# A change to a kernel

A Trainium2 kernel in raw Bass. Each change is traced through the code before it is run; then its result is given, and at the end why.

## The inputs

From the reference program:

~~~python
D_MODEL = 1024
BATCH = 1
SEQ = 256
DEPTH = 2
N_MIXERS = 2
N_EVEN = (DEPTH + 1) // 2
N_ODD = DEPTH // 2
NORM_EPS = 1e-6
RWKV_HEAD_DIM = 64
RWKV_HEADS = D_MODEL // RWKV_HEAD_DIM
LORA_DECAY = 64
LORA_AAA = 64
LORA_MV = 32
LORA_GATE = 160
LNX_EPS = 64e-5
N_SHIFT_MIX = 6
S5_GROUP = 16
S5_GROUPS = D_MODEL // S5_GROUP
S5_STATE = 64
S5_DT_MIN = 1e-3
S5_DT_MAX = 1e-1
S5_EIG_MAX = -1e-4
D_FF = 2816
N_EXPERTS = 8
TOP_K = 2
D_EXPERT = 3584
MOE_BLOCK = 256
kernel_name = 'rwkv7_s5_moe_hybrid'
~~~

## The kernel

This version passes the check below. Parts that the changes do not touch are left out, as marked.

~~~python
from contextlib import ExitStack
import math
import numpy as np
import concourse.bass as bass
from concourse import mybir
F32 = mybir.dt.float32
I32 = mybir.dt.int32
U32 = mybir.dt.uint32
ALU = mybir.AluOpType
ACT = mybir.ActivationFunctionType
F32R = mybir.dt.float32r
AX_X = mybir.AxisListType.X
P = 128
D = 1024
T = 256
KC = D // P
HEADS, HD = 16, 64
FF, FE, NEXP = 2816, 3584, 8
STATES = 64
CH = 64
# ... lines 21 to 26 left out
NGLU = 8
NRING = 4
# ... lines 29 to 32 left out
NQ = 4
# ... lines 34 to 40 stand in the diff
          "k_k", "k_a", "r_k", "ln_w", "ln_b", "s5_d", "glu_a", "glu_b"]
C_ID, C_ONE, C_HEAD, C_M2, C_EYE, C_LVL = 0, 128, 256, 384, 512, 576
C_CUM = C_LVL + LEVELS * CH
C_IOTA = C_CUM + 128
C_TOK = C_IOTA + 128
C_E8 = C_TOK + 256
C_RST = C_E8 + 8
C_HSEL = C_RST + 512
C_SPR = C_HSEL + 64
C_END = C_SPR + 256
# ... lines 51 to 73 left out
def build(nc, xT, prm_d, con_d, wsq, wffn, wglu, wmoe, lora1_d, lora2_d, s5p_d, s5b_d, s5c_d, rout_d, out_d):
    with ExitStack() as ctx:
        base = 16512
        usable = 229368
        def at(name, shape, dt, off_kb=None, off=None):
            o = base + (int(off_kb * 1024) if off is None else off)
            n = int(np.prod(shape[1:])) * 4
            assert o + n <= usable, (name, o, n)
            return nc.alloc_sbuf_tensor_at(name, shape, dt, offset=o)
        names = {}
        def S(name):
            if name not in names:
                names[name] = ctx.enter_context(nc.semaphore(name))
            return names[name]
        RING = at("RING", [P, NRING, NARROW], F32, 0)
        RLO = at("RLO", [P, NRING, NARROW], F32R, 0)
        RHI = at("RHI", [P, 2, NARROW], F32R, 32)
# ... lines 91 to 96 left out
        CON = at("CON", [P, C_END], F32, 80)
# ... lines 98 to 133 left out
        AR = at("AR", [P, KC, 2, 2, 2, CH], F32, r(64))
        WC = at("WC", [P, KC, 4], F32, off=r(116) * 1024)
# ... lines 136 to 155 left out
        WOH = [at(f"WOH{n}", [P, NARROW], F32R, o) for n, o in enumerate((48, r(104)))]
# ... lines 157 to 163 left out
        BK = [CW[:, STEP], CW[:, 0], BK2[:, :, :, :]]
# ... lines 165 to 186 left out
        S5P = at("S5P", [P, 3, 32], F32, r(112))
# ... lines 188 to 218 stand in the diff
        head_ones = CON[:, C_HEAD:C_HEAD + P]
        def prm(name, j=None):
            o = PARAMS.index(name) * KC
            if j is None:
                return PRM[:, o:o + KC].unsqueeze(2).to_broadcast([P, KC, T])
# ... lines 224 to 226 left out
        def flat(ap):
            return ap.rearrange("p a b -> p (a b)")
        def item(n):
            return RING[:, n % NRING, :], S(f"f_in{n % NRING}"), 16 * (n // NRING + 1)
        def glu_in(t):
            if t < NRING:
# ... lines 233 to 246 stand in the diff
        RG_AT = (None, 0, 2, 1)
        G_BANK = (5, 6, 7, 3)
        W_BANK = (6, 0, 1, 2)
        SUM_BANK = (7, 7, 3, 0, 4)
        SPREAD_BANK = {0: 3, 1: 3, 2: 4, 4: 0}
# ... lines 252 to 255 left out
        def spread_scale(n, chunks):
            first = SPREAD_BANK[n]
            return PS[:, first:first + 4, 0:QT].unsqueeze(1).to_broadcast([P, chunks, 4, QT])
        halves = (slice(0, KC // 2), slice(KC // 2, KC))
        block = ctx.enter_context(nc.Block())
        def chain(eng, name):
            count = [0]
            def link(ins):
                count[0] += 1
                ins.then_inc(S(name), 1)
                eng.wait_ge(S(name), count[0])
            return link
        @block.sync
        def _(sp):
# ... lines 270 to 281 left out
            for n in range(NRING, NSQ):
                sp.wait_ge(S("used"), n - NRING + 1)
                load(n, wsq[ORDER[n]])
            for t in range(NFFN):
                if t < 2:
                    sp.wait_ge(S("used"), 13 + t)
                else:
                    sp.wait_ge(S("f_alo"), 2 * (t - 1))
                sp.dma_start(FRA[:, t % 2, :], wffn[t][:, 0:NARROW]).then_inc(S(f"fa_in{t % 2}"), 16)
                if t < 2:
                    sp.wait_ge(S("used"), 15)
                else:
                    sp.wait_ge(S("f_blo"), t - 1)
                sp.dma_start(FRB[:, t % 2, :], wffn[t][:, NARROW:WIDE]).then_inc(S(f"fb_in{t % 2}"), 16)
            sp.wait_ge(S("used"), NSQ + NFFN)
            for t in range(NGLU):
# ... lines 298 to 327 stand in the diff
                pair = slice(2 * g, 2 * g + 2)
                sp.wait_ge(S("n_out"), 24 + 2 * (g + 1))
                sp.dma_start(out_d[:, pair, :], HN[:, pair, :]).then_inc(S("out_sent"), 16)
            sp.wait_ge(S("out_sent"), 16 * NG)
        @block.scalar
        def _(act):
            def square(n, sq, chunks):
                act.activation(flat(sq[:, chunks, :]), flat(HT[:, chunks, :]), ACT.Square).then_inc(S("sq"), 1)
            def root(n):
                act.wait_ge(S("n_var"), SUMMED[n])
                act.activation(NT[:, 0:QT], NT[:, 0:QT], ACT.Sqrt).then_inc(S("n_std"), 1)
            act.wait_ge(S("padded"), 1)
            act.activation(NT[:, 0:1], ONE0[:, 0:1], ACT.Sqrt)
            for n, h in enumerate(halves):
                act.wait_ge(S(f"x_in{n}"), 16)
                square(0, XX, h)
            act.wait_ge(S("const_in"), 16)
            for j in range(KC):
                if j == KC // 2:
                    root(0)
                act.activation(HNP[:, j, 1:T + 1], HT[:, j, :], ACT.Copy, scale=prm("mix0", j)).then_inc(S("x_gain"), 1)
# ... lines 349 to 545 left out
            for t in range(NFFN):
# ... lines 547 to 552 left out
                act.activation(FHH[:, t % 2, :], FHF[:, t % 2, :], ACT.Copy).then_inc(S("f_hh"), 1)
# ... lines 554 to 564 left out
            root(2)
# ... lines 566 to 588 stand in the diff
            act.wait_ge(S("t_rstd"), 1)
            for b in range(2):
                act.wait_ge(S("xt_ps"), b + 1)
                act.activation(XTOK[:, b, :], flat(PS[:, 1 + 3 * b:3 + 3 * b, :]), ACT.Copy, scale=RT[:, b, 13, 0:1])\
# ... lines 593 to 649 stand in the diff
            root(4)
        @block.tensor
        def _(pe):
            def norm_part(n, sq, part, start, stop, per=1):
                pe.wait_ge(S("sq"), (0, 2, 6, 10, 17)[n] + part + 1)
                one = ONE0[:, :] if n == 0 else ones
                for k in range(part * per, part * per + per):
                    for q in range(4):
                        mm = pe.matmul(PS[32 * q:32 * q + 32, SUM_BANK[n], 0:QT], one[:, 0:32], sq[:, k, q * QT:(q + 1) * QT],
# ... lines 659 to 1107 left out
            for g in range(NG):
# ... lines 1109 to 1115 stand in the diff
                    if part == 0 or cc == 0:
                        pe.wait_ge(S("n_out"), 16 + (c + 1 if part == 0 else KC))
                    for m in range(2):
                        for i in range(STEP):
                            for q in range(NQ):
                                first = m * T + cc * CHUNKS
                                mm = pe.matmul(PS[:, 4 * part + q, first:first + CHUNKS], BBT[STEP - 1 - i][strip(q), m, c, :],
                                               by_step(HN[strip(q), c, :])[:, :, i], start=i == 0, stop=i == STEP - 1,
                                               tile_position=(32 * q, 0), skip_group_check=True)
                                if cc == 3 and m == 1 and i == STEP - 1:
                                    mm.then_inc(S("bu_ps"), 1)
            def taps(part):
                for c in range(4 * part, 4 * part + 4):
                    pe.wait_ge(S("s_lin"), c // 2 + 1)
                    for d in range(STEP):
                        for q in range(NQ):
                            out = by_step(PS[strip(q), c // 2, c % 2 * T:(c % 2 + 1) * T])
                            pe.matmul(out[:, :, d:STEP], TAP[c // 4][strip(q), c % 4, d, :],
                                      by_step(HN[strip(q), c, :])[:, :, 0:STEP - d], start=c % 2 == 0 and d == 0, stop=False,
                                      tile_position=(32 * q, 32 * q), skip_group_check=True)
# ... lines 1136 to 1196 left out
            def turn_tokens(b, chunks):
                for k in chunks:
                    tr = pe.transpose(PS[:, 1 + 3 * b + k // 4, k % 4 * P:(k % 4 + 1) * P], HG[:, k, b * P:(b + 1) * P], ident)
# ... lines 1200 to 1202 left out
            route_part(NGLU - 1).then_inc(S("logits"), 1)
            square_part(NGLU - 1).then_inc(S("n_sum"), 1)
# ... lines 1205 to 1207 left out
            cum, m0, m1 = CON[:, C_CUM:C_CUM + P], RT[:, 0, 5, 0:8], RT[:, 1, 5, 0:8]
            pe.matmul(PS[:, 7, 0:16].rearrange("p (b e) -> p b e", b=2), cum, RT[:, :, 5, 0:8], start=True, stop=True,
                      skip_group_check=True)
# ... lines 1211 to 1266 stand in the diff
                    out = half(5 + n // 2 % 2, n % 2)
                    pe.matmul(out, OH[:, n * P:(n + 1) * P], SELT[:, :], start=True, stop=False)
# ... lines 1269 to 1291 stand in the diff
            pe.wait_ge(S("xt_sb"), 2)
            gather(0)
            pe.wait_ge(S("pos"), 1)
            block(0, True, False)
# ... lines 1296 to 1314 stand in the diff
                    mm = pe.matmul(out, OL[:, n * P:(n + 1) * P], SELT[:, :], start=False, stop=True)
                mm.then_inc(S("scat_ps"), 1)
            norm(4, SQE)
        @block.vector
        def _(dve):
            link = chain(dve, "dve_chain")
            tt, ts, stt = dve.tensor_tensor, dve.tensor_scalar, dve.scalar_tensor_tensor
            banks0, banks4 = flat(PS[:, 0:4, :]), flat(PS[:, 4:8, :])
            def scale_of_tokens(n):
                dve.wait_ge(S("n_sum"), SUMMED[n])
                ts(NT[:, 0:QT], PS[:, SUM_BANK[n], 0:QT], 1.0 / D, NORM_EPS, ALU.mult, ALU.add).then_inc(S("n_var"), 1)
# ... lines 1326 to 1704 left out
            for n in range(2 * NQ):
                if n < 2 * NQ - 1:
                    turn_by(n + 1)
# ... lines 1708 to 1723 stand in the diff
                dve.wait_ge(S("g_mul"), t + 1)
# ... lines 1725 to 1740 stand in the diff
                link(dve.max(RT[:, b, 1, 0:8], RT[:, b, 0, 0:8]))
            dve.wait_ge(S("n_sum"), SUMMED[3])
            ts(both(12, 1), PS[:, 3, 0:2].rearrange("p (b e) -> p b e", b=2), 1.0 / D, NORM_EPS, ALU.mult, ALU.add)\
# ... lines 1744 to 1757 left out
            link(stt(POS[:, :, 0:8], PS[:, 7, 0:16].rearrange("p (b e) -> p b e", b=2), 1.0, both(5), ALU.add, ALU.mult))
            def slots(col):
                for n in range(2):
                    ts(SEL[:, n, :], iota1, POS[:, n, bass.ds(col, 1)], None, ALU.is_equal).then_inc(S("sel"), 1)
# ... lines 1762 to 1771 stand in the diff
            link(tt(both(9, 1), both(8, 1), both(7, 1), ALU.mult))
# ... lines 1773 to 1867 stand in the diff
# ... lines 1868 to 1874 left out
        def _(pool):
# ... lines 1876 to 1904 left out
            for n in range(2 * NQ):
# ... lines 1906 to 1909 left out
                for x, trig in ((SPC, COS), (SPS, SIN)):
                    tt(x[:, :, :], SGS[:, v, :, :], trig[:, n:n + 1, :].to_broadcast([P, 2, T]), ALU.mult).then_inc(S("s_prod"), 1)
# ... lines 1912 to 1914 left out
                tt(PQ[:, q, 0, :], SPC[:, 0, :], SPS[:, 1, :], ALU.subtract).then_inc(S("s_prod"), 1)
# ... lines 1916 to 1922 stand in the diff
                tt(HN[:, h, :], HT[:, h, :], of_half, ALU.mult).then_inc(S("end_g"), 1)
def kernel(**inputs):
# ... lines 1925 to 1927 left out
    col = lambda v: v.reshape(KC, P).T
# ... lines 1929 to 1973 left out
~~~

## The check

Each version is built for the chip and then run in the instruction-level simulator with its race detector on. The run must end, and the outputs must be finite and agree with the reference within bounds. A version can fail by a data race, a semaphore race, a deadlock, NaN or inf, wrong values, a read of memory that it has not written, or a refusal by the build. The simulator fills memory that was never written with NaN and refuses most reads of bytes that still belong to an earlier tile.

## Change 1, to the kernel above

~~~diff
--- before.py
+++ after.py
@@ -34,7 +34,13 @@
 CHUNKS = T // STEP
 FM = FE // P
 NP = FM // 2
-PAIR_SLOT = (0, 1, 2, 3, 0, 1, 2, 0, 1, 2, 0, 1, 2, 3)
+SLOTS = 96
+STRIPS = SLOTS // 32
+GROUPS = FM * STRIPS // 4
+RA, RB = 7, 7
+LAG = 3
+MORE = 5
+GU_BANK = (0, 1, 4)
 WIDE, NARROW = 3 * D, 2 * D
 LEVELS = 6
 PARAMS = ["mix0", "mix1", "ffn0", "ffn1", "final", "mu0", "mu1", "mu2", "mu3", "mu4", "mu5", "w0", "a0",
@@ -188,31 +194,27 @@
         S5T = at("S5T", [P, 21, 32], F32, off=r(112) * 1024 + 384)
         DD = at("DD", [P, KC, 32], F32, off=r(115) * 1024 + 512)
         E32 = at("E32", [P, 32], F32, off=r(115) * 1024 + 384)
-        EXA = [at(f"EXA{n}", [P, 2, NARROW], F32, o) for n, o in enumerate((r(0), r(16), r(32), 0))]
-        EXB = [at(f"EXB{n}", [P, 2, D], F32, o) for n, o in enumerate((r(48), r(100), 16, r(64)))]
-        LOA = [at(f"LOA{n}", [P, 2, NARROW], F32R, o) for n, o in enumerate((r(0), r(16), r(32), 0))]
-        LOB = [at(f"LOB{n}", [P, 2, D], F32R, o) for n, o in enumerate((r(48), r(100), 16, r(64)))]
-        WH = at("WH", [P, 4, WIDE], F32R, 24)
-        SEL = at("SEL", [P, 2, P], F32, r(60))
-        SELT = at("SELT", [P, T], F32R, r(61))
-        MSG = at("MSG", [P, 2, P], F32, r(62))
-        MHF = at("MHF", [P, 2, P], F32, r(63))
-        XTOK = at("XTOK", [P, 2, D], F32, r(72))
-        XGH = at("XGH", [P, KC, P], F32R, r(80))
-        XGL = at("XGL", [P, KC, P], F32R, r(84))
-        MHH = at("MHH", [P, 2, P], F32R, r(88))
-        MHL = at("MHL", [P, 2, P], F32R, r(89))
-        OH = at("OH", [P, D], F32R, r(92))
-        OL = at("OL", [P, D], F32R, r(96))
-        SQE = at("SQE", [P, KC, T], F32, r(100))
+        EXA = [at(f"EXA{n}", [P, 2, NARROW], F32, o) for n, o in enumerate((r(0), r(16), r(32), 0, 16, 32, 48))]
+        EXB = [at(f"EXB{n}", [P, D], F32, o) for n, o in enumerate((r(48), r(52), r(72), r(76), r(96), r(100), 64))]
+        SEL = at("SEL", [P, 2, SLOTS], F32, r(70))
+        SELT = at("SELT", [SLOTS, T], F32R, r(71))
+        MSG = at("MSG", [P, P], F32, r(104))
+        MHF = at("MHF", [P, P], F32, off=r(104) * 1024 + 512)
+        MHT = at("MHT", [P, FM // 7 * SLOTS], F32, r(105))
+        XTOK = at("XTOK", [P, 2, D], F32, r(56))
+        XGT = at("XGT", [P, KC, SLOTS], F32, r(64))
+        OH = at("OH", [SLOTS, D], F32R, r(80))
+        OL = at("OL", [SLOTS, D], F32R, r(84))
+        OQ = at("OQ", [SLOTS, D // 4], F32, r(88))
+        SQE = at("SQE", [P, KC, T], F32, r(0))
         HG = at("HG", [P, KC, T], F32, r(80))
         RT = at("RT", [P, 2, 16, 16], F32, r(109))
-        POS = at("POS", [P, 2, 16], F32, r(111))
-        GAT = at("GAT", [P, 2, 16], F32, off=r(111) * 1024 + 128)
-        GSL = at("GSL", [P, 1], F32, off=r(111) * 1024 + 256)
-        GCOL = at("GCOL", [P, 2, 1], F32, off=r(111) * 1024 + 384)
-        META = at("META", [1, 24], I32, off=r(111) * 1024 + 416)
-        OV = at("OV", [P, 16, 8], F32, off=r(111) * 1024 + 512)
+        POS = at("POS", [P, 2, 24], F32, r(111))
+        GAT = at("GAT", [P, 2, 24], F32, off=r(111) * 1024 + 192)
+        GSL = at("GSL", [SLOTS, 1], F32, off=r(111) * 1024 + 384)
+        GCOL = at("GCOL", [P, 2, 1], F32, off=r(111) * 1024 + 416)
+        META = at("META", [1, 28], I32, off=r(111) * 1024 + 448)
+        OV = at("OV", [P, 14, 8], F32, off=r(111) * 1024 + 576)
         IDX = at("IDX", [P, 2, 8], U32, r(112))
         PS = ctx.enter_context(nc.psum_tensor("PS", [P, 8, 512], F32))
         ident, ones = CON[:, C_ID:C_ID + P], CON[:, C_ONE:C_ONE + P]
@@ -233,14 +235,16 @@
                 return S(f"f_in{t}"), 16 * (len(range(t, NSQ, NRING)) + 1)
             part = "ab"[(t - NRING) // 2]
             return S(f"f{part}_in{t % 2}"), 16 * (NFFN // 2 + 1)
-        def expert_in(part, b, n):
-            slot = PAIR_SLOT[n // 2]
-            turn = PAIR_SLOT[:n // 2].count(slot) + 1
-            return S(f"m{part}_in{slot}"), (b * PAIR_SLOT.count(slot) + turn) * 16
-        def slot_before(p):
-            return max(x for x in range(p - NP, p) if PAIR_SLOT[x % NP] == PAIR_SLOT[p])
-        def after(b, p):
-            return (b, p) if p < NP else (b + 1, p - NP)
+        def rows_in(b, p):
+            return S(f"ma_in{p % RA}"), (b * (NP // RA) + p // RA + 1) * 16
+        def down_in(b, i):
+            of_ring, turn = i % RB, (b * (FM // RB) + i // RB + 1) * 16
+            if of_ring < NRING:
+                return S(f"f_in{of_ring}"), turn + glu_in(of_ring)[1]
+            return S(f"mb_in{of_ring}"), turn
+        def pair_done(b, p):
+            return b * GROUPS + 3 * (p // 2) + 2 + p % 2
+        strip = lambda q: slice(32 * q, 32 * q + 32)
         ROUNDS = {4: (0, 0), 5: (0, 2), 6: (None, 0), 8: (1, 0), 9: (1, 2), 10: (2, 0), 11: (2, 2), 12: (3, 0), 13: (3, 2)}
         TURNED = (0, 6, 10, 14)
         Y_BANK = (4, 0, 1, 2)
@@ -298,30 +302,33 @@
                 sp.dma_start(GLUW[:, t, :], wglu[t]).then_inc(glu_in(t)[0], 16)
             def load_a(b, p, ex):
                 two = wmoe[bass.ds(ex * FM + 2 * p, 2)].rearrange("e p c -> p e c")
-                sp.dma_start(EXA[PAIR_SLOT[p]][:, :, :], two[:, :, 0:NARROW]).then_inc(expert_in("a", b, 2 * p)[0], 16)
-            def load_b(b, p, ex):
-                two = wmoe[bass.ds(ex * FM + 2 * p, 2)].rearrange("e p c -> p e c")
-                sp.dma_start(EXB[PAIR_SLOT[p]][:, :, :], two[:, :, NARROW:WIDE]).then_inc(expert_in("b", b, 2 * p)[0], 16)
+                sp.dma_start(EXA[p % RA][:, :, :], two[:, :, 0:NARROW]).then_inc(rows_in(b, p)[0], 16)
+            def load_b(b, i, ex):
+                one = wmoe[bass.ds(ex * FM + i, 1)].rearrange("e p c -> p (e c)")
+                sp.dma_start(EXB[i % RB][:, :], one[:, NARROW:WIDE]).then_inc(down_in(b, i)[0], 16)
             def load_block(b, ex, first=False):
-                for p in range(NP + 1):
+                for p in range(NP + LAG):
                     if p < NP:
-                        if not first or slot_before(p) >= 0:
-                            sp.wait_ge(S("m_ps2"), b * NP + slot_before(p) + 1)
-                        elif p == 3:
-                            sp.wait_ge(S("glu_used"), 2)
+                        if p >= RA:
+                            sp.wait_ge(S("m_gu"), pair_done(b, p - RA))
+                        elif not first:
+                            sp.wait_ge(S("m_gu"), pair_done(b - 1, p - RA + NP))
+                        elif p >= 3:
+                            sp.wait_ge(S("glu_used"), 2 * (p - 3) + 1)
                         load_a(b, p, ex)
-                    if p > 0:
-                        if not first or slot_before(p - 1) >= 0:
-                            sp.wait_ge(S("m_used"), b * NP + slot_before(p - 1) + 1)
-                        elif p == 4:
-                            sp.wait_ge(S("glu_used"), NGLU)
-                        load_b(b, p - 1, ex)
+                    if p >= LAG:
+                        for i in (2 * (p - LAG), 2 * (p - LAG) + 1):
+                            if not first or i >= RB:
+                                sp.wait_ge(S("m_used"), b * FM + i - RB + 1)
+                            elif i == RB - 1:
+                                sp.wait_ge(S("glu_used"), NGLU)
+                            load_b(b, i, ex)
             sp.wait_ge(S("yq_ps"), KC)
             load_block(0, 0, True)
             for b in range(1, NEXP - 1):
                 load_block(b, b)
             sp.wait_ge(S("meta"), 1)
-            last_block = sp.value_load(META[0:1, 0:1], min_val=NEXP - 1, max_val=NEXP + 2)
+            last_block = sp.value_load(META[0:1, 0:1], min_val=NEXP - 1, max_val=NEXP - 1 + MORE)
             with sp.Fori(NEXP - 1, last_block + 1) as b:
                 load_block(b, sp.value_load(META[0:1, bass.ds(b + 1, 1)], min_val=0, max_val=NEXP - 1))
             for g in range(NG):
@@ -566,23 +573,12 @@
             for c in range(0, KC, 2):
                 act.wait_ge(S("yq_ps"), c + 2)
                 act.activation(flat(HN[:, c:c + 2, :]), PS[:, c // 2, :], ACT.Gelu_apprx_tanh).then_inc(S("s_y"), 1)
-            def hi_a(b, n):
-                act.wait_ge(*expert_in("a", b, n))
-                act.activation(WH[:, n % 4, 0:NARROW], EXA[PAIR_SLOT[n // 2]][:, n % 2, :], ACT.Copy).then_inc(S("m_ahi"), 1)
-            def hi_b(b, n):
-                act.wait_ge(*expert_in("b", b, n))
-                act.activation(WH[:, n % 4, NARROW:WIDE], EXB[PAIR_SLOT[n // 2]][:, n % 2, :], ACT.Copy).then_inc(S("m_bhi"), 1)
             for t in range(NGLU):
                 act.wait_ge(S("glu_used"), t + 1)
                 act.activation(GSG[:, t % 4, :], half(4 + t % 4, 1), ACT.Sigmoid, bias=prm("glu_b", t)).then_inc(S("g_sig"), 1)
                 if t < NGLU - 1:
                     act.wait_ge(S("h_out"), 8 + t + 1)
                     square(3, SQG, slice(t, t + 1))
-                if t in (4, 5):
-                    hi_a(0, t - 4)
-                    hi_b(0, t - 4)
-                elif t == 6:
-                    hi_a(0, 2)
             act.activation(RT[:, 0, 14, 0:1], ones[:, 0:1], ACT.Sqrt)
             act.wait_ge(S("n_var"), SUMMED[3])
             act.activation(RT[:, :, 12, 0:1], RT[:, :, 12, 0:1], ACT.Sqrt).then_inc(S("n_std"), 1)
@@ -593,57 +589,52 @@
                    .then_inc(S("xt_sb"), 1)
             act.wait_ge(S("mask"), 2)
             act.activation(RT[:, :, 7, 0:1], RT[:, :, 6, 0:1], ACT.Exp).then_inc(S("gate_exp"), 1)
+            def gate(b, g):
+                act.wait_ge(S("m_gu"), b * GROUPS + g + 1)
+                if g > 0 or not isinstance(b, int) or b > 0:
+                    act.wait_ge(S("m_mul"), b * GROUPS + g)
+                act.activation(MSG[:, :], PS[:, GU_BANK[g % 3], 0:P], ACT.Silu).then_inc(S("m_silu"), 1)
             def gathered(b):
                 act.wait_ge(S("xg_ps"), b + 2)
-                act.activation(flat(XGH[:, :, :]), flat(PS[:, 5:7, :]), ACT.Copy).then_inc(S("xg_hi"), 1)
-            def gate(b, p):
-                act.wait_ge(S("m_ps2"), b * NP + p + 1)
-                act.activation(MSG[:, :, :], PS[:, p % 2, :].rearrange("p (e t) -> p e t", e=2)[:, :, 0:P], ACT.Silu)\
-                   .then_inc(S("m_silu"), 1)
-            def turned(b, p):
-                act.wait_ge(S("ht_ps"), b * NP + p + 1)
-                act.activation(flat(MHH[:, :, :]), PS[:, 4, 0:2 * P], ACT.Copy).then_inc(S("m_hh"), 1)
-            def step(b, p, first, last):
-                fresh = first and p == 0
-                gate(b, p)
-                if p == NP - 1 and not last:
-                    gathered(b + 1)
-                if p + 2 < NP or not last:
-                    hi_a(*after(b, p + 2)[:1], 2 * after(b, p + 2)[1])
-                if p == 0 and not first:
-                    act.wait_ge(S("m_used"), b * NP)
-                    act.activation(OH[:, :], flat(PS[:, 2:4, :]), ACT.Copy, scale=GSL[:, 0:1]).then_inc(S("o_hi"), 1)
-                if p + 2 < NP or not last:
-                    hi_a(after(b, p + 2)[0], 2 * after(b, p + 2)[1] + 1)
-                turned(b, p)
-                if p + 1 < NP or not last:
-                    if not fresh:
-                        act.wait_ge(S("m_used"), b * NP + p)
-                    for e in range(2):
-                        hi_b(after(b, p + 1)[0], 2 * after(b, p + 1)[1] + e)
-                if p == 3:
-                    act.wait_ge(S("selt_ps"), b + 1)
-                    act.activation(SELT[:, :], PS[:, 7, 0:T], ACT.Copy).then_inc(S("selt"), 1)
+                act.activation(flat(XGT[:, halves[1], :]), PS[:, 6, 0:4 * SLOTS], ACT.Copy).then_inc(S("xg_act"), 1)
+            def turned(b, g):
+                act.wait_ge(S("ht_ps"), b * GROUPS + g + 1)
+                act.activation(MHT[:, g % 3 * P:(g % 3 + 1) * P], PS[:, 7, 384:512], ACT.Copy).then_inc(S("m_ht"), 1)
+            def out_high(blocks):
+                act.wait_ge(S("m_used"), blocks * FM)
+                act.activation(OH[:, 0:768], flat(PS[:, 2:4, :])[0:SLOTS, 0:768], ACT.Copy, scale=GSL[:, 0:1]).then_inc(S("o_hi"), 1)
+                act.wait_ge(S("o_q"), blocks * STRIPS)
+                act.activation(OH[:, 768:D], OQ[:, :], ACT.Copy, scale=GSL[:, 0:1]).then_inc(S("o_hi"), 1)
             def steps(b, first, last):
-                for p in range(NP):
-                    step(b, p, first, last)
+                for g in range(GROUPS):
+                    if g > 0 or not first:
+                        turned(b, g - 1)
+                    gate(b, g)
+                    if g == 0 and not first:
+                        out_high(b)
+                    if g == GROUPS - 1 and not last:
+                        gathered(b + 1)
+                    if g == 6:
+                        act.wait_ge(S("selt_ps"), b + 1)
+                        act.activation(SELT[:, :], PS[0:SLOTS, 7, 0:T], ACT.Copy).then_inc(S("selt"), 1)
             act.wait_ge(S("xg_ps"), 1)
-            act.activation(flat(XGH[:, halves[0], :]), PS[:, 5, :], ACT.Copy).then_inc(S("xg_hi"), 1)
-            act.wait_ge(S("xg_ps"), 2)
-            act.activation(flat(XGH[:, halves[1], :]), PS[:, 6, :], ACT.Copy).then_inc(S("xg_hi"), 1)
-            hi_a(0, 3)
+            act.activation(flat(XGT[:, halves[1], :]), PS[:, 6, 0:4 * SLOTS], ACT.Copy).then_inc(S("xg_act"), 1)
             steps(0, True, False)
             for b in range(1, NEXP - 2):
                 steps(b, False, False)
             act.wait_ge(S("meta"), 1)
-            last_block = act.value_load(META[0:1, 0:1], min_val=NEXP - 1, max_val=NEXP + 2)
+            last_block = act.value_load(META[0:1, 0:1], min_val=NEXP - 1, max_val=NEXP - 1 + MORE)
             with act.Fori(NEXP - 2, last_block) as b:
                 steps(b, False, False)
             steps(last_block, False, True)
+            turned(last_block, GROUPS - 1)
             act.activation(NT[:, 0:1], ones[:, 0:1], ACT.Sqrt)
-            for n in range(2):
+            for n in range(STRIPS):
                 act.wait_ge(S("end_ps"), n + 1)
-                act.activation(OH[:, n * 512:(n + 1) * 512], PS[:, 2 + n, :], ACT.Copy, scale=GSL[:, 0:1]).then_inc(S("o_hi"), 1)
+                act.activation(OH[:, n * 256:(n + 1) * 256], flat(PS[:, 2:4, :])[0:SLOTS, n * 256:(n + 1) * 256], ACT.Copy,
+                               scale=GSL[:, 0:1]).then_inc(S("o_hi"), 1)
+            act.wait_ge(S("o_q"), last_block * STRIPS + STRIPS)
+            act.activation(OH[:, 768:D], OQ[:, :], ACT.Copy, scale=GSL[:, 0:1]).then_inc(S("o_hi"), 1)
             for n, h in enumerate(halves):
                 act.wait_ge(S("h_moe"), 2 * last_block + n + 3)
                 square(4, SQE, h)
@@ -1109,7 +1100,6 @@
                 norm_part(2, SQ2, g, g == 0, g == NG - 1, 2)
             spread_rows(2)
             by_step = lambda x: x.rearrange("p (n i) -> p n i", i=STEP)
-            strip = lambda q: slice(32 * q, 32 * q + 32)
             def drive(part):
                 for cc in range(4):
                     c = 4 * part + cc
@@ -1211,56 +1201,61 @@
             pe.matmul(PS[:, 7, 8:16], ones, m0, start=False, stop=True, skip_group_check=True).then_inc(S("logits"), 1)
             pe.matmul(PS[:, 0, 32:40], ones, m0, start=True, stop=False)
             pe.matmul(PS[:, 0, 32:40], ones, m1, start=False, stop=True).then_inc(S("logits"), 1)
-            def gate_up(b, p, turn_of=None):
-                pe.wait_ge(S("m_alo"), b * FM + 2 * p + 2)
+            def gate_up(b, g, turn_of=None):
+                quad, r = divmod(g, 3)
+                if r < 2:
+                    pe.wait_ge(*rows_in(b, 2 * quad + r))
                 for k in range(KC):
                     if k == KC // 2 and turn_of:
                         turn(*turn_of)
-                    elif k == KC // 2:
-                        pe.wait_ge(S("xg_lo"), 2)
-                    cols = slice(k * T, (k + 1) * T)
-                    hi, lo = WH[:, 2 * (p % 2):2 * (p % 2) + 2, cols], LOA[PAIR_SLOT[p]][:, :, cols]
-                    for m, (x, w) in enumerate(((XGH, hi), (XGH, lo), (XGL, hi))):
-                        mm = pe.matmul(PS[:, p % 2, :], x[:, k, :], w, start=k == 0 and m == 0, stop=k == KC - 1 and m == 2)
-                mm.then_inc(S("m_ps2"), 1)
-            def turn(b, p):
-                pe.wait_ge(S("m_mul"), b * NP + p + 1)
-                for e in range(2):
-                    tr = pe.transpose(PS[:, 4, e * P:(e + 1) * P], MHF[:, e, :], ident)
-                tr.then_inc(S("ht_ps"), 1)
-            def down_part(p, e, c, start, stop):
-                cols = slice(c * 512, (c + 1) * 512)
-                hi, lo = WH[:, (2 * p + e) % 4, NARROW + c * 512:NARROW + (c + 1) * 512], LOB[PAIR_SLOT[p % NP]][:, e, cols]
-                for m, (x, w) in enumerate(((MHH, hi), (MHH, lo), (MHL, hi))):
-                    mm = pe.matmul(PS[:, 2 + c, :], x[:, e, :], w, start=start and m == 0, stop=stop and m == 2,
-                                   skip_group_check=True)
+                    for a in range(4):
+                        e, s = divmod(4 * r + a, STRIPS)
+                        mm = pe.matmul(PS[strip(a), GU_BANK[r], 0:T], XGT[:, k, strip(s)],
+                                       EXA[(2 * quad + e // 2) % RA][:, e % 2, k * T:(k + 1) * T], start=k == 0, stop=k == KC - 1,
+                                       tile_position=(0, 32 * a), skip_group_check=True)
+                mm.then_inc(S("m_gu"), 1)
+            def turn(b, g):
+                pe.wait_ge(S("m_mul"), b * GROUPS + g + 1)
+                for a in range(4):
+                    mm = pe.matmul(PS[strip(a), 7, 384:512], MHF[:, strip(a)], ident, start=True, stop=True,
+                                   tile_position=(0, 32 * a), skip_group_check=True)
+                mm.then_inc(S("ht_ps"), 1)
+            def down_region(i, r, start, stop):
+                for a in range(4):
+                    quarter, s = (r, a) if a < STRIPS else (STRIPS, r)
+                    mm = pe.matmul(PS[strip(a), 2 + r // 2, r % 2 * 256:(r % 2 + 1) * 256],
+                                   MHT[:, i % 4 * SLOTS + 32 * s:i % 4 * SLOTS + 32 * s + 32],
+                                   EXB[i % RB][:, quarter * 256:(quarter + 1) * 256], start=start and r != 1, stop=stop,
+                                   tile_position=(0, 32 * a), skip_group_check=True)
                 return mm
-            def down(b, p):
-                pe.wait_ge(S("m_blo"), b * FM + 2 * p + 2)
-                pe.wait_ge(S("m_hl"), b * NP + p + 1)
-                for e in range(2):
-                    for c in range(2):
-                        mm = down_part(p, e, c, p == 0 and e == 0, p % NP == NP - 1 and e == 1)
+            def down(b, i):
+                pe.wait_ge(*down_in(b, i))
+                for r in range(STRIPS):
+                    mm = down_region(i, r, i == 0, i == FM - 1)
                 mm.then_inc(S("m_used"), 1)
+            def downs_after(b, g):
+                pe.wait_ge(S("m_ht"), b * GROUPS + g + 1)
+                quad, r = divmod(g, 3)
+                for i in ((0,), (1,), (2, 3))[r]:
+                    down(b, 4 * quad + i)
             def gather(b):
                 pe.wait_ge(S("sel"), 3 * b + 2)
                 for k in range(KC):
                     for n in range(2):
-                        mm = pe.matmul(PS[:, 5 + k // 4, k % 4 * P:(k % 4 + 1) * P], XTOK[:, n, k * P:(k + 1) * P],
-                                       SEL[:, n, :], start=n == 0, stop=n == 1)
-                    if isinstance(b, int) and b == 0 and k == KC // 2 - 1:
-                        mm.then_inc(S("xg_ps"), 1)
+                        for a in range(4):
+                            first = k * P + 32 * a
+                            mm = pe.matmul(PS[strip(a), 5 + k // 4, k % 4 * SLOTS:(k % 4 + 1) * SLOTS], XTOK[:, n, first:first + 32],
+                                           SEL[:, n, :], start=n == 0, stop=n == 1, tile_position=(0, 32 * a), skip_group_check=True)
                 mm.then_inc(S("xg_ps"), 1)
             def slots_back(b):
                 pe.wait_ge(S("sel"), 3 * b + 3)
                 for n in range(2):
-                    pe.transpose(PS[:, 7, n * P:(n + 1) * P], SEL[:, n, :], ident)
+                    pe.transpose(PS[0:SLOTS, 7, n * P:(n + 1) * P], SEL[:, n, :], ident)
                 for n in range(2):
-                    mm = pe.matmul(PS[:, 7, T:T + 1], SEL[:, n, :], GCOL[:, n, :], start=n == 0, stop=n == 1,
+                    mm = pe.matmul(PS[0:SLOTS, 7, T:T + 1], SEL[:, n, :], GCOL[:, n, :], start=n == 0, stop=n == 1,
                                    skip_group_check=True)
                 mm.then_inc(S("selt_ps"), 1)
             def scatter(blocks, part):
-                pe.wait_ge(S("o_lo"), blocks)
                 if part == 1:
                     pe.wait_ge(S("h_moe"), 2 * blocks + 1)
                 for n in range(4 * part, 4 * part + 4):
@@ -1269,23 +1264,27 @@
                     mm = pe.matmul(out, OL[:, n * P:(n + 1) * P], SELT[:, :], start=False, stop=True)
                 mm.then_inc(S("scat_ps"), 1)
             def block(b, first, last):
-                pe.wait_ge(S("xg_lo"), 1 if first else b + 2)
-                for p in range(NP):
-                    if p > 0:
-                        gate_up(b, p, (b, p - 1))
-                        if p == 1 and not first:
+                pe.wait_ge(S("xg_act"), 1 if first else b + 1)
+                pe.wait_ge(S("xg_dve"), 1 if first else b + 1)
+                for g in range(GROUPS):
+                    if g == 0 and first:
+                        gate_up(b, 0)
+                    elif g == 0:
+                        gate_up(b, 0, (b, -1))
+                        pe.wait_ge(S("m_ht"), b * GROUPS)
+                        for i in (FM - 2, FM - 1):
+                            down(b - 1, i)
+                    else:
+                        gate_up(b, g, (b, g - 1))
+                        if g == 1 and not first:
+                            pe.wait_ge(S("o_lo"), 2 * b)
                             scatter(b, 0)
-                        down(b, p - 1)
-                        if p == 1 and not first:
+                        downs_after(b, g - 1)
+                        if g == 2 and not first:
                             scatter(b, 1)
-                    elif first:
-                        gate_up(b, 0)
-                    else:
-                        gate_up(b, 0, (b, -1))
-                        down(b, -1)
-                    if p == 3:
+                    if g == 5:
                         slots_back(b)
-                    if p == NP - 2 and not last:
+                    if g == GROUPS - 4 and not last:
                         if not first:
                             pe.wait_ge(S("h_moe"), 2 * b + 2)
                         gather(b + 1)
@@ -1296,19 +1295,20 @@
             for b in range(1, NEXP - 2):
                 block(b, False, False)
             pe.wait_ge(S("meta"), 1)
-            last_block = pe.value_load(META[0:1, 0:1], min_val=NEXP - 1, max_val=NEXP + 2)
+            last_block = pe.value_load(META[0:1, 0:1], min_val=NEXP - 1, max_val=NEXP - 1 + MORE)
             with pe.Fori(NEXP - 2, last_block) as b:
                 block(b, False, False)
             block(last_block, False, True)
-            turn(last_block, NP - 1)
-            pe.wait_ge(S("m_blo"), last_block * FM + FM)
-            pe.wait_ge(S("m_hl"), last_block * NP + NP)
-            for c in range(2):
-                for e in range(2):
-                    mm = down_part(NP - 1, e, c, False, e == 1)
+            turn(last_block, GROUPS - 1)
+            pe.wait_ge(S("m_ht"), last_block * GROUPS + GROUPS)
+            for i in (FM - 2, FM - 1):
+                pe.wait_ge(*down_in(last_block, i))
+            for r in range(STRIPS):
+                for i in (FM - 2, FM - 1):
+                    mm = down_region(i, r, False, i == FM - 1)
                 mm.then_inc(S("end_ps"), 1)
             for part in range(2):
-                pe.wait_ge(S("o_lo"), last_block + part + 1)
+                pe.wait_ge(S("o_lo"), 2 * last_block + part + 1)
                 for n in range(4 * part, 4 * part + 4):
                     out = half((5, 0)[part] + n // 2 % 2, n % 2)
                     pe.matmul(out, OH[:, n * P:(n + 1) * P], SELT[:, :], start=True, stop=False)
@@ -1708,16 +1708,6 @@
                 scan(n)
                 if n < 2 * NQ - 1:
                     rotate(n + 1)
-            def lo_a(b, n):
-                dve.wait_ge(S("m_ahi"), b * FM + n + 1)
-                slot = PAIR_SLOT[n // 2]
-                tt(LOA[slot][:, n % 2, :], EXA[slot][:, n % 2, :], WH[:, n % 4, 0:NARROW].bitcast(F32), ALU.subtract)\
-                    .then_inc(S("m_alo"), 1)
-            def lo_b(b, n):
-                dve.wait_ge(S("m_bhi"), b * FM + n + 1)
-                slot = PAIR_SLOT[n // 2]
-                tt(LOB[slot][:, n % 2, :], EXB[slot][:, n % 2, :], WH[:, n % 4, NARROW:WIDE].bitcast(F32), ALU.subtract)\
-                    .then_inc(S("m_blo"), 1)
             for t in range(NGLU):
                 dve.wait_ge(S("g_sig"), t + 1)
                 stt(GHF[:, t % 4, :], half(4 + t % 4, 0), prm("glu_a", t), GSG[:, t % 4, :], ALU.add, ALU.mult).then_inc(S("g_mul"), 1)
@@ -1725,16 +1715,11 @@
                 tt(HT[:, t, :], HT[:, t, :], GHF[:, t % 4, :], ALU.add).then_inc(S("h_out"), 1)
                 dve.wait_ge(S("h_out"), 8 + t + 1)
                 ts(HG[:, t, :], HT[:, t, :], prm("ffn1", t), None, ALU.mult).then_inc(S("hg"), 1)
-                if t in (4, 5):
-                    lo_a(0, t - 4)
-                    lo_b(0, t - 4)
-                elif t == 6:
-                    lo_a(0, 2)
             tt(SQG[:, NGLU - 1, :], HT[:, NGLU - 1, :], HT[:, NGLU - 1, :], ALU.mult).then_inc(S("hg"), 1)
             both = lambda n, w=8: RT[:, :, n, 0:w]
             wide = lambda n, c=0: RT[:, :, n, c:c + 1].to_broadcast([P, 2, 8])
             iota8 = CON[:, C_E8:C_E8 + 8].unsqueeze(1).to_broadcast([P, 2, 8])
-            iota1 = CON[:, C_TOK:C_TOK + P]
+            iota1 = CON[:, C_TOK:C_TOK + SLOTS]
             dve.wait_ge(S("logits"), 1)
             link(dve.tensor_copy(both(0), PS[:, 0, 0:16].rearrange("p (b e) -> p b e", b=2)))
             for b in range(2):
@@ -1762,10 +1747,12 @@
             def slot_gates(col):
                 dve.tensor_copy(GCOL[:, :, :], GAT[:, :, bass.ds(col, 1)]).then_inc(S("sel"), 1)
             slots(0)
-            v = lambda n, w=8: OV[0:1, n, 0:w]
+            over, rank, pick = OV[0:1, 0:2, :], OV[0:1, 2:4, :], OV[0:1, 4:6, :]
             dve.wait_ge(S("logits"), 3)
-            ts(v(0), PS[0:1, 0, 32:40], float(P), None, ALU.is_gt).then_inc(S("pos"), 1)
-            link(ts(POS[:, :, 8:16], POS[:, :, 0:8], -float(P), None, ALU.add))
+            ts(OV[0:1, 0, :], PS[0:1, 0, 32:40], float(SLOTS), None, ALU.is_gt).then_inc(S("pos"), 1)
+            ts(OV[0:1, 1, :], PS[0:1, 0, 32:40], float(2 * SLOTS), None, ALU.is_gt).then_inc(S("pos"), 1)
+            for n in (1, 2):
+                link(ts(POS[:, :, 8 * n:8 * n + 8], POS[:, :, 0:8], -float(n * SLOTS), None, ALU.add))
             dve.wait_ge(S("gate_exp"), 1)
             link(ts(both(8, 1), both(7, 1), 1.0, None, ALU.add))
             link(dve.reciprocal(both(8, 1), both(8, 1)))
@@ -1773,95 +1760,92 @@
             link(tt(both(10), both(3), wide(8), ALU.mult))
             link(tt(both(11), both(4), wide(9), ALU.mult))
             link(tt(GAT[:, :, 0:8], both(10), both(11), ALU.add))
-            link(dve.tensor_copy(GAT[:, :, 8:16], GAT[:, :, 0:8]))
+            for n in (1, 2):
+                link(dve.tensor_copy(GAT[:, :, 8 * n:8 * n + 8], GAT[:, :, 0:8]))
             slot_gates(0)
             def blocks_in_order():
-                link(dve.tensor_tensor_scan(v(1), CON[0:1, C_ONE:C_ONE + 8], v(0), 0.0, ALU.mult, ALU.add))
-                link(tt(v(1), v(1), v(0), ALU.mult))
-                link(dve.tensor_reduce(OV[0:1, 4, 0:1], v(0), AX_X, ALU.add))
-                link(ts(OV[0:1, 4, 0:1], OV[0:1, 4, 0:1], float(NEXP - 1), None, ALU.add))
-                for k in range(3):
-                    link(ts(v(3), v(1), float(k + 1), None, ALU.is_equal))
-                    link(tt(v(3), v(3), CON[0:1, C_E8:C_E8 + 8], ALU.mult))
-                    link(dve.tensor_reduce(OV[0:1, 2, k:k + 1], v(3), AX_X, ALU.add))
-                link(ts(OV[0:1, 2, 4:7], OV[0:1, 2, 0:3], float(NEXP), None, ALU.add))
-                link(dve.tensor_copy(META[0:1, 0:1], OV[0:1, 4, 0:1]))
+                wide_row = lambda x: x.rearrange("p a b -> p (a b)")
+                experts = CON[0:1, C_E8:C_E8 + 8].unsqueeze(1).to_broadcast([1, 2, 8])
+                link(dve.tensor_tensor_scan(wide_row(rank), CON[0:1, C_ONE:C_ONE + 16], wide_row(over), 0.0, ALU.mult, ALU.add))
+                link(tt(rank, rank, over, ALU.mult))
+                link(dve.tensor_reduce(OV[0:1, 8, 0:1], wide_row(over), AX_X, ALU.add))
+                link(ts(OV[0:1, 8, 0:1], OV[0:1, 8, 0:1], float(NEXP - 1), None, ALU.add))
+                for k in range(MORE):
+                    link(ts(wide_row(pick), wide_row(rank), float(k + 1), None, ALU.is_equal))
+                    link(tt(OV[0:1, 6:8, :], pick, experts, ALU.mult))
+                    link(dve.tensor_reduce(OV[0:1, 9, k:k + 1], wide_row(OV[0:1, 6:8, :]), AX_X, ALU.add))
+                    link(tt(wide_row(pick), wide_row(pick), CON[0:1, C_TOK + 7:C_TOK + 23], ALU.mult))
+                    link(dve.tensor_reduce(OV[0:1, 10, k:k + 1], wide_row(pick), AX_X, ALU.add))
+                link(dve.tensor_copy(META[0:1, 0:1], OV[0:1, 8, 0:1]))
                 link(dve.tensor_copy(META[0:1, 1:9], CON[0:1, C_E8:C_E8 + 8]))
-                link(dve.tensor_copy(META[0:1, 9:12], OV[0:1, 2, 0:3]))
-                link(dve.tensor_copy(META[0:1, 12:20], CON[0:1, C_E8:C_E8 + 8]))
-                dve.tensor_copy(META[0:1, 20:23], OV[0:1, 2, 4:7]).then_inc(S("meta"), 1)
-            def product(b, p):
-                dve.wait_ge(S("m_silu"), b * NP + p + 1)
-                tt(MHF[:, :, :], MSG[:, :, :], PS[:, p % 2, :].rearrange("p (e t) -> p e t", e=2)[:, :, P:2 * P], ALU.mult)\
-                    .then_inc(S("m_mul"), 1)
-            def turned(b, p):
-                dve.wait_ge(S("m_hh"), b * NP + p + 1)
-                tt(flat(MHL[:, :, :]), PS[:, 4, 0:2 * P], flat(MHH[:, :, :]).bitcast(F32), ALU.subtract).then_inc(S("m_hl"), 1)
+                link(dve.tensor_copy(META[0:1, 9:9 + MORE], OV[0:1, 9, 0:MORE]))
+                link(dve.tensor_copy(META[0:1, 14:22], CON[0:1, C_E8:C_E8 + 8]))
+                dve.tensor_copy(META[0:1, 22:22 + MORE], OV[0:1, 10, 0:MORE]).then_inc(S("meta"), 1)
+            def product(b, g):
+                dve.wait_ge(S("m_silu"), b * GROUPS + g + 1)
+                if g > 0 or not isinstance(b, int) or b > 0:
+                    dve.wait_ge(S("ht_ps"), b * GROUPS + g)
+                tt(MHF[:, :], MSG[:, :], PS[:, GU_BANK[g % 3], P:2 * P], ALU.mult).then_inc(S("m_mul"), 1)
             def gathered(b):
-                dve.wait_ge(S("xg_hi"), b + 2)
-                tt(flat(XGL[:, :, :]), flat(PS[:, 5:7, :]), flat(XGH[:, :, :]).bitcast(F32), ALU.subtract).then_inc(S("xg_lo"), 1)
+                dve.wait_ge(S("xg_ps"), b + 2)
+                dve.tensor_copy(flat(XGT[:, halves[0], :]), PS[:, 5, 0:4 * SLOTS]).then_inc(S("xg_dve"), 1)
+            def last_quarter(n):
+                dve.tensor_copy(OQ[strip(n), :], flat(PS[:, 2:4, :])[96:128, n * 256:(n + 1) * 256]).then_inc(S("o_q"), 1)
             def out_low(blocks):
-                dve.wait_ge(S("o_hi"), blocks)
-                stt(OL[:, :], flat(PS[:, 2:4, :]), GSL[:, 0:1], OH[:, :].bitcast(F32), ALU.mult, ALU.subtract)\
+                dve.wait_ge(S("m_used"), blocks * FM)
+                for n in range(STRIPS):
+                    last_quarter(n)
+                dve.wait_ge(S("o_hi"), 2 * blocks - 1)
+                stt(OL[:, 0:768], flat(PS[:, 2:4, :])[0:SLOTS, 0:768], GSL[:, 0:1], OH[:, 0:768].bitcast(F32), ALU.mult, ALU.subtract)\
                     .then_inc(S("o_lo"), 1)
+                dve.wait_ge(S("o_hi"), 2 * blocks)
+                stt(OL[:, 768:D], OQ[:, :], GSL[:, 0:1], OH[:, 768:D].bitcast(F32), ALU.mult, ALU.subtract).then_inc(S("o_lo"), 1)
             def add(blocks, part):
                 h = halves[part]
                 dve.wait_ge(S("scat_ps"), 2 * blocks + 1 + part)
                 tt(flat(HT[:, h, :]), flat(HT[:, h, :]), flat(PS[:, 5:7, :]), ALU.add).then_inc(S("h_moe"), 1)
-            def step(b, p, first, last):
-                product(b, p)
-                if p == NP - 1 and not last:
-                    gathered(b + 1)
-                if p == 1 and not first:
-                    add(b, 0)
-                more_a, more_b = p + 2 < NP or not last, p + 1 < NP or not last
-                if more_a:
-                    lo_a(after(b, p + 2)[0], 2 * after(b, p + 2)[1])
-                if p == 0 and not first:
-                    out_low(b)
-                if p == 1 and not first:
-                    add(b, 1)
-                if more_a:
-                    lo_a(after(b, p + 2)[0], 2 * after(b, p + 2)[1] + 1)
-                turned(b, p)
-                if more_b:
-                    for e in range(2):
-                        lo_b(after(b, p + 1)[0], 2 * after(b, p + 1)[1] + e)
-                if p == 3:
-                    dve.wait_ge(S("selt"), b + 1)
-                    dve.tensor_copy(GSL[:, :], PS[:, 7, T:T + 1]).then_inc(S("gsl"), 1)
-                if p == 4 and not last:
-                    dve.wait_ge(S("gsl"), b + 1)
-                    col = b + 1 if isinstance(b, int) else \
-                        dve.value_load(META[0:1, bass.ds(b + 13, 1)], min_val=0, max_val=2 * NEXP - 1)
-                    slots(col)
-                    slot_gates(col)
             def steps(b, first, last):
-                for p in range(NP):
-                    step(b, p, first, last)
-                    if p == 5 and first:
-                        dve.wait_ge(S("pos"), 1)
+                for g in range(GROUPS):
+                    product(b, g)
+                    if g == 0 and not first:
+                        out_low(b)
+                    if g in (1, 2) and not first:
+                        add(b, g - 1)
+                    if g == 6:
+                        dve.wait_ge(S("selt"), b + 1)
+                        dve.tensor_copy(GSL[:, :], PS[0:SLOTS, 7, T:T + 1]).then_inc(S("gsl"), 1)
+                    if g == 8 and not last:
+                        dve.wait_ge(S("gsl"), b + 1)
+                        col = b + 1 if isinstance(b, int) else \
+                            dve.value_load(META[0:1, bass.ds(b + 15, 1)], min_val=0, max_val=3 * NEXP - 1)
+                        slots(col)
+                        slot_gates(col)
+                    if g == 9 and first:
+                        dve.wait_ge(S("pos"), 2)
                         blocks_in_order()
-            dve.wait_ge(S("xg_hi"), 1)
-            tt(flat(XGL[:, halves[0], :]), PS[:, 5, :], flat(XGH[:, halves[0], :]).bitcast(F32), ALU.subtract)\
-                .then_inc(S("xg_lo"), 1)
-            dve.wait_ge(S("xg_hi"), 2)
-            tt(flat(XGL[:, halves[1], :]), PS[:, 6, :], flat(XGH[:, halves[1], :]).bitcast(F32), ALU.subtract)\
-                .then_inc(S("xg_lo"), 1)
-            lo_a(0, 3)
+                    if g == GROUPS - 1 and not last:
+                        gathered(b + 1)
+            dve.wait_ge(S("xg_ps"), 1)
+            dve.tensor_copy(flat(XGT[:, halves[0], :]), PS[:, 5, 0:4 * SLOTS]).then_inc(S("xg_dve"), 1)
             steps(0, True, False)
             for b in range(1, NEXP - 2):
                 steps(b, False, False)
             dve.wait_ge(S("meta"), 1)
-            last_block = dve.value_load(META[0:1, 0:1], min_val=NEXP - 1, max_val=NEXP + 2)
+            last_block = dve.value_load(META[0:1, 0:1], min_val=NEXP - 1, max_val=NEXP - 1 + MORE)
             with dve.Fori(NEXP - 2, last_block) as b:
                 steps(b, False, False)
             steps(last_block, False, True)
-            for n in range(2):
-                dve.wait_ge(S("o_hi"), last_block + n + 1)
-                cols = slice(n * 512, (n + 1) * 512)
-                stt(OL[:, cols], PS[:, 2 + n, :], GSL[:, 0:1], OH[:, cols].bitcast(F32), ALU.mult, ALU.subtract)\
-                    .then_inc(S("o_lo"), 1)
+            for n in range(STRIPS):
+                dve.wait_ge(S("end_ps"), n + 1)
+                last_quarter(n)
+            for n in range(STRIPS):
+                dve.wait_ge(S("o_hi"), 2 * last_block + n + 1)
+                cols = slice(n * 256, (n + 1) * 256)
+                low = stt(OL[:, cols], flat(PS[:, 2:4, :])[0:SLOTS, cols], GSL[:, 0:1], OH[:, cols].bitcast(F32), ALU.mult, ALU.subtract)
+                if n == 1:
+                    low.then_inc(S("o_lo"), 1)
+            dve.wait_ge(S("o_hi"), 2 * last_block + STRIPS + 1)
+            stt(OL[:, 768:D], OQ[:, :], GSL[:, 0:1], OH[:, 768:D].bitcast(F32), ALU.mult, ALU.subtract).then_inc(S("o_lo"), 1)
             for n, h in enumerate(halves):
                 dve.wait_ge(S("scat_ps"), 2 * last_block + 3 + n)
                 bank = (5, 0)[n]
@@ -1916,7 +1900,7 @@
                 tt(PQ[:, q, 1, :], SPS[:, 0, :], SPC[:, 1, :], ALU.add).then_inc(S("s_prod"), 1)
             gain = PARAMS.index("final") * KC
             pool.wait_ge(S("meta"), 1)
-            last_block = pool.value_load(META[0:1, 0:1], min_val=NEXP - 1, max_val=NEXP + 2)
+            last_block = pool.value_load(META[0:1, 0:1], min_val=NEXP - 1, max_val=NEXP - 1 + MORE)
             for n, h in enumerate(halves):
                 pool.wait_ge(S("h_moe"), 2 * last_block + n + 3)
                 of_half = PRM[:, gain + 4 * n:gain + 4 * n + 4].unsqueeze(2).to_broadcast([P, KC // 2, T])
~~~

### Trace

1. Hunks in order.
   - Constants: 96 slots, 3 strips, `GROUPS` = 28*3/4 = 21, rings `RA` = `RB` = 7, `LAG` = 3, `MORE` = 5, `GU_BANK` = (0, 1, 4).
   - Buffers: seven `EXA` (16 KiB each), seven `EXB` (4 KiB each); `XTOK`, `XGT`, `SEL`, `SELT`, `MHT`, `OH`, `OL`, `OQ`, `SQE` moved or new; `POS`, `GAT`, `META`, `OV` resized.
   - Helpers: `rows_in` on `ma_in*`; `down_in` on `f_in0..3` and `mb_in4..6`; `pair_done`.
   - SP: loads wait on `m_gu`, `m_used`, `glu_used`.
   - ScalarE: weight splitting removed; `gate`, `turned`, `out_high`, `SELT` copy, end copies.
   - PE: column-tiled `gate_up`, `turn` into bank 7, `down_region` into banks 2-3, `gather`, `slots_back`, end regions.
   - VectorE: overflow ordering for five extra blocks, `product`, `last_quarter`, `out_low`, end products. Pool: `max_val` of its `value_load` only.

2. Layout. `EXA` takes r(0)-r(48) and 0-64; `EXB` takes r(48)-r(56), r(72)-r(80), r(96)-r(104) and 64-68. `XTOK` is r(56)-r(64), `XGT` r(64)-r(67), `SEL` r(70), `SELT` r(71). `OH`, `OL`, `OQ` run r(80)-r(89). `MHT` is 4*96*4 = 1536 bytes at r(105). Inside r(111): `POS` 0-192, `GAT` 192-384, `GSL` 384-388, `GCOL` 416-424, `META` 448-560, `OV` 576-1024, then `IDX`. Among the printed MoE buffers, `SQE` reuses `EXA0` only after `h_moe` of the last block, which follows all PE reads, and `HG` shares with `OH`/`OL` after routing. What occupied r(72)-r(80) and r(96)-r(100) before the loads is in lines left out.

3. Group bookkeeping. For r = 0 the four (e, s) are (0,0), (0,1), (0,2), (1,0); r = 1 gives (1,1), (1,2), (2,0), (2,1); r = 2 gives (2,2) and (3,0..2). An even pair is read in r = 0 and 1, an odd one in r = 1 and 2, so `pair_done` = 21b + 3*(p//2) + 2 + p%2 is exact: p = 0 gives 2, p = 1 gives 3, p = 13 gives 21. The `EXA` reuse wait at p = 7 is `pair_done(b, 0)`, and in a later block p = 0 waits for pair 7 of the block before. These close.

4. `EXB` reuse: `b * FM + i - RB + 1` at i = 7 is 28b + 1, the completion of `down(b, 0)`; at i = 0, b = 1 it is 22, the completion of index 21 in slot 0. `downs_after` covers (0,), (1,), (2, 3) per quad, each requiring finished strips. Sums close at 28 per block.

5. First-block loads against the GLU weights. For p = 3..6 the wait is `2 * (p - 3) + 1`: 1, 3, 5, 7. Old `EXA3` at 0 waited for 2 before `EXB2` at 16 was loaded. If the eight 8 KiB `GLUW` tiles start at 8 KiB, tile 0 ends at 16, tiles 1-2 at 32, tiles 3-4 at 48, 5-6 at 64 and tile 7 at 72. Then 1, 3, 5, 7 and `NGLU` for `EXB6` are exactly enough. The placement line is left out, but nothing printed contradicts it.

6. Same loads, by semaphore. `down_in` puts `EXB` i = 0..3 on `f_in0..3`, with a count starting from `glu_in(of_ring)[1]`. That names the semaphore that also announces `GLUW` tile i. Does tile i's wait pass before `EXB` i may increment? At p = 3, after `glu_used` >= 1, the inner loop takes i = 0 and 1 and reaches `load_b(b, i, ex)`; with `first` true and i < 7 there is no further wait. Tile 0 is done, so i = 0 is safe. For i = 1, the printed lines show only that `glu_used` >= 1 proves tile 0. The load of `GLUW` tile 1 and the load of `EXB1` may both be adding to `f_in1` while tile 1's consumer waits for `glu_in(1)[1]`.

7. The same at p = 4: `glu_used` >= 3 covers tiles 0-2, and loads i = 2 and i = 3 follow. i = 2 is covered; i = 3 adds to `f_in3` with tile 3 not proven by the printed lines. The SP queue does not settle it: the Trainium skill's DMA page says that DMAs of one issuer do not complete in FIFO order and that two in-flight DMAs sharing a semaphore can satisfy a wait with mixed increments. Nothing printed shows that `yq_ps` >= `KC` proves the tile loads. ScalarE's and VectorE's printed GLU loops hold no wait on these semaphores, so the consumer is PE, in lines left out. Unless those lines await tile 1 before tile 0's `glu_used`, different increments can meet that wait. The old loads used separate `ma_in`/`mb_in` names.

8. `ma_in`: turn (2b + p//7 + 1)*16; the second load of a slot waits for PE's use of the first. `mb_in4..6` likewise. Closed.

9. Bank 7. `slots_back` after g = 5 writes columns 0:257; `turn` writes 384:512 of the same bank. ScalarE's `SELT` copy and VectorE's `GSL` copy run at g = 6 after `gate`/`product`. PE's `turn(b, 6)` waits only for `m_mul`, which `product(b, 6)` raises without waiting for either copy. Nothing orders PE's write after those reads. Columns are disjoint, but the bank and quadrants coincide, and the skill's PSUM page counts that as a collision. PE has `downs_after(b, 5)` and half of `gate_up` in between, so actual overlap is unlikely.

10. Final regions. `end_ps` is raised after r = 0, in bank 2 columns 0:256; PE goes straight on to r = 1, bank 2 columns 256:512, while ScalarE reads partitions 0:96 and VectorE partitions 96:128 of columns 0:256. This is another same-bank overlap, a likely one in time, at the kernel's end. In `out_high`/`out_low` ScalarE's copy and `last_quarter` are split by quadrant, which closes that pair.

11. Operands. `last_quarter` moves partitions 96:128 to a 32-aligned strip; `stt` inputs start at partition 0; GpSimd touches no PSUM. The transpose of a [128, 96] `SEL` gives [96, 128]. `start` for r = 1 is withheld so that r = 0's bits in bank 2 survive, and cleared bits make r = 1's first write overwrite. `OQ` and both parts of `OH` are written before `OL` reads them (`o_hi` 2b-1, then 2b).

12. Overflow: two rows of eight are ranked, five picks, and the row factors from `CON[C_TOK+7...]` supply columns 8-23 if that table is slot numbers starting at 1. `META` holds 1+8+5+8+5 = 27 of 28 words. Closed.

13. Weighing: the earliest exposed fault is the shared `f_in1`/`f_in3` in block 0, dependent on PE's hidden per-tile waits. The bank-2 and bank-7 overlaps come later and touch disjoint columns. The forecast is a semaphore race, with a bank conflict the next likely result.

Verdict before the run: it fails with a semaphore race (chance of passing: 24 in 100).

### Result

The version failed with a data race.

~~~text
PsumBankConflict: PSUM bank conflict (core 0): PE WRITE(PS) and the earlier DVE READ(PS) both use PSUM bank 7, partitions 0-31, and nothing orders them: the earlier instruction is DVE instruction #694 and engine PE is only synchronized with DVE instructions through #693.
Prior Instruction I-20239 : DVE TensorCopy wait:S[selt]>=1 out=[dt.float32@GSL_190_set:[[1, 96], [1, 1]]] in=[dt.float32@PS_set+3840:[[4096, 96], [1, 1]]]  update:S[gsl]++1
Current Instruction I-9043 :  PE Matmult wait:S[m_mul]>=7 out=[dt.float32@PS_set+3968:[[4096, 32], [1, 128]]] in=[dt.float32@CON_58_set:[[2312, 128], [1, 128]], dt.float32@MHF_178_set:[[128, 128], [1, 32]]] start_tensor_calc=True stop_tensor_calc=True tile_size=(128, 32) tile_position=(0, 0) 
~~~

## Why change 1 failed

Another version passed the same check. Against the failing version (the hunks that bear on the fault; 2 others are left out):

~~~diff
--- before.py
+++ after.py
@@ -595,7 +596,7 @@
                     act.wait_ge(S("m_mul"), b * GROUPS + g)
                 act.activation(MSG[:, :], PS[:, GU_BANK[g % 3], 0:P], ACT.Silu).then_inc(S("m_silu"), 1)
             def gathered(b):
-                act.wait_ge(S("xg_ps"), b + 2)
+                act.wait_ge(S("xg_ps"), b + 1)
                 act.activation(flat(XGT[:, halves[1], :]), PS[:, 6, 0:4 * SLOTS], ACT.Copy).then_inc(S("xg_act"), 1)
             def turned(b, g):
                 act.wait_ge(S("ht_ps"), b * GROUPS + g + 1)
@@ -614,7 +615,7 @@
                         out_high(b)
                     if g == GROUPS - 1 and not last:
                         gathered(b + 1)
-                    if g == 6:
+                    if g == 5:
                         act.wait_ge(S("selt_ps"), b + 1)
                         act.activation(SELT[:, :], PS[0:SLOTS, 7, 0:T], ACT.Copy).then_inc(S("selt"), 1)
             act.wait_ge(S("xg_ps"), 1)
@@ -629,10 +630,9 @@
             steps(last_block, False, True)
             turned(last_block, GROUPS - 1)
             act.activation(NT[:, 0:1], ones[:, 0:1], ACT.Sqrt)
-            for n in range(STRIPS):
+            for n, cols in enumerate((slice(512, 768), slice(0, 512))):
                 act.wait_ge(S("end_ps"), n + 1)
-                act.activation(OH[:, n * 256:(n + 1) * 256], flat(PS[:, 2:4, :])[0:SLOTS, n * 256:(n + 1) * 256], ACT.Copy,
-                               scale=GSL[:, 0:1]).then_inc(S("o_hi"), 1)
+                act.activation(OH[:, cols], flat(PS[:, 2:4, :])[0:SLOTS, cols], ACT.Copy, scale=GSL[:, 0:1]).then_inc(S("o_hi"), 1)
             act.wait_ge(S("o_q"), last_block * STRIPS + STRIPS)
             act.activation(OH[:, 768:D], OQ[:, :], ACT.Copy, scale=GSL[:, 0:1]).then_inc(S("o_hi"), 1)
             for n, h in enumerate(halves):
@@ -1207,6 +1207,8 @@
                     pe.wait_ge(*rows_in(b, 2 * quad + r))
                 for k in range(KC):
                     if k == KC // 2 and turn_of:
+                        if g == 6:
+                            pe.wait_ge(S("gsl"), b + 1)
                         turn(*turn_of)
                     for a in range(4):
                         e, s = divmod(4 * r + a, STRIPS)
@@ -1303,9 +1305,10 @@
             pe.wait_ge(S("m_ht"), last_block * GROUPS + GROUPS)
             for i in (FM - 2, FM - 1):
                 pe.wait_ge(*down_in(last_block, i))
-            for r in range(STRIPS):
-                for i in (FM - 2, FM - 1):
-                    mm = down_region(i, r, False, i == FM - 1)
+            for regions in ((2,), (0, 1)):
+                for r in regions:
+                    for i in (FM - 2, FM - 1):
+                        mm = down_region(i, r, False, i == FM - 1)
                 mm.then_inc(S("end_ps"), 1)
             for part in range(2):
                 pe.wait_ge(S("o_lo"), 2 * last_block + part + 1)
@@ -1787,7 +1790,7 @@
                     dve.wait_ge(S("ht_ps"), b * GROUPS + g)
                 tt(MHF[:, :], MSG[:, :], PS[:, GU_BANK[g % 3], P:2 * P], ALU.mult).then_inc(S("m_mul"), 1)
             def gathered(b):
-                dve.wait_ge(S("xg_ps"), b + 2)
+                dve.wait_ge(S("xg_ps"), b + 1)
                 dve.tensor_copy(flat(XGT[:, halves[0], :]), PS[:, 5, 0:4 * SLOTS]).then_inc(S("xg_dve"), 1)
             def last_quarter(n):
                 dve.tensor_copy(OQ[strip(n), :], flat(PS[:, 2:4, :])[96:128, n * 256:(n + 1) * 256]).then_inc(S("o_q"), 1)
@@ -1811,7 +1814,7 @@
                         out_low(b)
                     if g in (1, 2) and not first:
                         add(b, g - 1)
-                    if g == 6:
+                    if g == 5:
                         dve.wait_ge(S("selt"), b + 1)
                         dve.tensor_copy(GSL[:, :], PS[0:SLOTS, 7, T:T + 1]).then_inc(S("gsl"), 1)
                     if g == 8 and not last:
@@ -1835,16 +1838,18 @@
             with dve.Fori(NEXP - 2, last_block) as b:
                 steps(b, False, False)
             steps(last_block, False, True)
-            for n in range(STRIPS):
-                dve.wait_ge(S("end_ps"), n + 1)
-                last_quarter(n)
-            for n in range(STRIPS):
-                dve.wait_ge(S("o_hi"), 2 * last_block + n + 1)
-                cols = slice(n * 256, (n + 1) * 256)
-                low = stt(OL[:, cols], flat(PS[:, 2:4, :])[0:SLOTS, cols], GSL[:, 0:1], OH[:, cols].bitcast(F32), ALU.mult, ALU.subtract)
-                if n == 1:
-                    low.then_inc(S("o_lo"), 1)
-            dve.wait_ge(S("o_hi"), 2 * last_block + STRIPS + 1)
+            def low_of(cols):
+                return stt(OL[:, cols], flat(PS[:, 2:4, :])[0:SLOTS, cols], GSL[:, 0:1], OH[:, cols].bitcast(F32), ALU.mult, ALU.subtract)
+            dve.wait_ge(S("end_ps"), 1)
+            last_quarter(2)
+            dve.wait_ge(S("o_hi"), 2 * last_block + 2)
+            low_of(slice(512, 768))
+            dve.wait_ge(S("end_ps"), 2)
+            last_quarter(0)
+            last_quarter(1)
+            dve.wait_ge(S("o_hi"), 2 * last_block + 3)
+            low_of(slice(0, 512)).then_inc(S("o_lo"), 1)
+            dve.wait_ge(S("o_hi"), 2 * last_block + 4)
             stt(OL[:, 768:D], OQ[:, :], GSL[:, 0:1], OH[:, 768:D].bitcast(F32), ALU.mult, ALU.subtract).then_inc(S("o_lo"), 1)
             for n, h in enumerate(halves):
                 dve.wait_ge(S("scat_ps"), 2 * last_block + 3 + n)
~~~

In block 0, VectorE runs `product(b, g)` for g = 6, which raises `m_mul` to 7, and only then the `GSL` copy from `PS[0:SLOTS, 7, T:T + 1]`. PE's `turn(0, 6)`, issued inside `gate_up` for g = 7, waits for `m_mul` >= 7 alone and writes `PS[strip(a), 7, 384:512]`. That wait covers the product, which is likely DVE #693, and not the copy after it, #694. Columns 256 and 384:512 are disjoint (offsets 3840 and 3968), but the message's rule is by bank and partitions: bank 7, 0-31. ScalarE's `SELT` copy at g = 6 is equally unordered.

The older kernel turned in bank 4, so `slots_back` had bank 7 to itself here.

The repair moves both copies to `if g == 5` and adds `pe.wait_ge(S("gsl"), b + 1)` before the turn made at g = 6. The `GSL` copy waits for `selt`, so one wait orders both reads before that turn and later ones in the block. This cures the race.

On a chip, the Trainium skill's PSUM page makes a TensorE write overlapping a VectorE read of one bank and quadrant a `PSUM_COLLISION`, with wrong data read. Whether the two overlap in time is not run.

The trace in hindsight. Step 9 found the exact pair, then set it aside as "actual overlap is unlikely"; the message asks only whether something orders the accesses. Step 13 ranked it below the shared `f_in` names of steps 6 and 7, although step 7 left that suspicion conditional. No printed hunk of the repair changes those names, and the version passes. Step 6 also said too much in "i < 7 there is no further wait": i = 6, `RB - 1`, waits for `glu_used` to reach `NGLU`, as step 5 had noted.

Step 10's end overlap was sound: the passing version fills and drains bank 3 first, `((2,), (0, 1))`, and signals bank 2 only once both its regions are done.

No step counted `xg_ps`. The change deletes the extra half-gather increment, so `gather(0)` and `gather(1)` bring it to 2, yet `gathered(1)` waits on both engines for `b + 2`, which is 3. `block(1)` needs `xg_act` and `xg_dve` from those copies, so PE would never gather again: by the printed counts a deadlock, masked by the earlier race and not run. The passing version waits for `b + 1`.

To carry over. When a change puts a new PE write into a bank that other engines still read, check that its wait covers the last read in that bank and quadrant, not merely an earlier instruction on the reader's queue. When an increment is deleted, recount every wait on that semaphore.
